# A change to a kernel

A Trainium2 kernel in raw Bass. Each change is traced through the code before it is run; then its result is given, and at the end why.

## The inputs

From the reference program:

~~~python
D_MODEL = 1024
BATCH = 1
SEQ = 256
DEPTH = 2
CONV_DIM = D_MODEL // 2
CONV_WIDTH = 31
POOL_WINDOWS = (2, 4, 8, 16)
N_POOL_GROUPS = len(POOL_WINDOWS)
POOL_DIM = D_MODEL // 2
POOL_GROUP_DIM = POOL_DIM // N_POOL_GROUPS
POOL_GROUP_OUT = D_MODEL // N_POOL_GROUPS
IN_SPLITS = (CONV_DIM, 2 * CONV_DIM, 2 * CONV_DIM + POOL_DIM, 2 * CONV_DIM + POOL_DIM + D_MODEL)
IN_COLS = 2 * CONV_DIM + POOL_DIM + 2 * D_MODEL
D_FF = 2816
N_EXPERTS = 8
TOP_K = 2
D_FF_EXPERT = 3584
RMS_EPS = 1e-6
LN_EPS = 1e-5
kernel_name = "hybrid_conv_pool_gated_moe_trunk"
_drawn_inputs = setup_inputs
def setup_inputs(seed: int = 0) -> dict:
    key = jax.random.key(seed)
    ks = iter(jax.random.split(key, 32))
    n_dense = (DEPTH + 1) // 2
    n_moe = DEPTH // 2
    f32 = jnp.float32
    def nrm(shape, scale):
        return jax.random.normal(next(ks), shape, f32) * scale
    def gain(shape):
        return 1.0 + 0.02 * jax.random.normal(next(ks), shape, f32)
    return {
        "x": nrm((BATCH, SEQ, D_MODEL), 1.0),
        "mix_norm": gain((DEPTH, D_MODEL)),
        "w_in": nrm((DEPTH, D_MODEL, IN_COLS), D_MODEL ** -0.5),
        "conv_dw": nrm((DEPTH, CONV_WIDTH, CONV_DIM), CONV_WIDTH ** -0.5),
        "conv_dw_b": nrm((DEPTH, CONV_DIM), 0.02),
        "conv_ln_g": gain((DEPTH, CONV_DIM)),
        "conv_ln_b": nrm((DEPTH, CONV_DIM), 0.02),
        "w_conv_out": nrm((DEPTH, CONV_DIM, D_MODEL), CONV_DIM ** -0.5),
        "w_pool": nrm((DEPTH, N_POOL_GROUPS, POOL_GROUP_DIM, POOL_GROUP_OUT), POOL_GROUP_DIM ** -0.5),
        "pool_scale": gain((DEPTH, D_MODEL)),
        "w_out": nrm((DEPTH, D_MODEL, D_MODEL), D_MODEL ** -0.5),
        "ffn_norm": gain((DEPTH, D_MODEL)),
        "dense_w_gate": nrm((n_dense, D_MODEL, D_FF), D_MODEL ** -0.5),
        "dense_w_up": nrm((n_dense, D_MODEL, D_FF), D_MODEL ** -0.5),
        "dense_w_down": nrm((n_dense, D_FF, D_MODEL), D_FF ** -0.5),
        "router_w": nrm((n_moe, D_MODEL, N_EXPERTS), D_MODEL ** -0.5),
        "moe_w_gate": nrm((n_moe, N_EXPERTS, D_MODEL, D_FF_EXPERT), D_MODEL ** -0.5),
        "moe_w_up": nrm((n_moe, N_EXPERTS, D_MODEL, D_FF_EXPERT), D_MODEL ** -0.5),
        "moe_w_down": nrm((n_moe, N_EXPERTS, D_FF_EXPERT, D_MODEL), D_FF_EXPERT ** -0.5),
        "final_norm": gain((D_MODEL,)),
    }
def setup_inputs(seed=0):
    import zlib
    import numpy as np
    out = dict(_drawn_inputs(seed))
    spreads = {}
    factors = {}
    for name, (base, spread) in spreads.items():
        noise = np.random.default_rng([zlib.crc32(name.encode()), seed]).standard_normal(out[name].shape)
        drawn = base * np.exp(spread * noise) if base else spread * noise
        out[name] = __import__('jax').numpy.asarray(drawn.astype(out[name].dtype))
    for name, factor in factors.items():
        out[name] = (out[name] * factor).astype(out[name].dtype)
    return out
~~~

## The kernel

This version passes the check below. Parts that the changes do not touch are left out, as marked.

~~~python
from contextlib import ExitStack
import numpy as np
import concourse.bass as bass
from concourse import mybir
ALU = mybir.AluOpType
ACT = mybir.ActivationFunctionType
AX_X = mybir.AxisListType.X
F32 = mybir.dt.float32
F32R = mybir.dt.float32r
I32 = mybir.dt.int32
P = 128
UNIT = 2048
RAW = 7
RMS_EPS, LN_EPS = 1e-6, 1e-5
SPLIT = 3
# ... lines 16 to 21 left out
    def at(self, sem, n):
        per = self.per_item.get(sem.name, 0)
        return n if self.item is None or not per else self.item * per + n
    def next(self, sem, step=1):
        self.n[sem.name] = self.n.get(sem.name, 0) + step
        return self.at(sem, self.n[sem.name])
def trunk_kernel(nc, x, mix_norm, w_in, conv_dw, conv_dw_b, conv_ln_g, conv_ln_b, w_conv_out, w_pool, pool_scale,
                 w_out, ffn_norm, dense_w_gate, dense_w_up, dense_w_down, router_w, moe_w_gate, moe_w_up,
                 moe_w_down, final_norm, out):
    _, S, D = x.shape
    L = w_in.shape[0]
    TAPS, CD = conv_dw.shape[1:]
    GROUPS, GD, GO = w_pool.shape[1:]
    FD = dense_w_gate.shape[2]
    E, _, FE = moe_w_gate.shape[1:]
    TB = S // P
    KD = D // P
    CC = CD // P
    N = 512
    PAD = TAPS - 1
# ... lines 42 to 49 stand in the diff
            first_of[c] = n
            continue
        fresh_one = first_of[c] if c not in last_add else None
        ADDS.append((c, fresh_one, n, last_add.get(c)))
# ... lines 54 to 60 stand in the diff
    k_rows = lambda w: w.rearrange("(k p) n -> p k n", p=P)
    def slab_units(w, c):
        return [(4, N, lambda j=j: k_rows(w)[:, 4 * j:4 * j + 4, c:c + N]) for j in range(2)]
    def row_units(w, r0, blocks):
# ... lines 65 to 77 stand in the diff
        units += [column_unit(w_conv_out[l], 0, c) for c in (0, N)]
        return units + [column_unit(w_out[l], k, c) for k in (0, 4) for c in (0, N)]
    def dense_units():
        g, u, d = dense_w_gate[0], dense_w_up[0], dense_w_down[0]
        units = []
        for c in range(DC):
            units += slab_units(g, c * N) + slab_units(u, c * N)
            if c:
                units += row_units(d, (c - 1) * 4, 4)
# ... lines 87 to 93 stand in the diff
    UI = FC * 6
# ... lines 95 to 98 left out
        units = []
# ... lines 100 to 112 left out
    seldom = [place for turn, place in enumerate(ring_order) if turn not in (0, 4)]
# ... lines 114 to 123 stand in the diff
        last_in[slot] = n
    for slot in range(PLACES):
# ... lines 126 to 130 left out
    with ExitStack() as ctx:
        def sb(name, shape, dt=F32):
            return ctx.enter_context(nc.sbuf_tensor(name, shape, dt))
        def sem(name):
            return ctx.enter_context(nc.semaphore(name))
        vecs = sb("vecs", [P, 56])
# ... lines 137 to 140 left out
        w_hi = sb("w_hi", [P, SPLIT, UNIT], F32R)
        w_lo = sb("w_lo", [P, SPLIT, UNIT], F32R)
        xs = sb("xs", [P, TB, D])
# ... lines 144 to 146 left out
        tokA = sb("tokA", [P, TB, N])
        tokP = sb("tokP", [P, TB, N])
        tap_prod = sb("tap_prod", [P, PRODS, S])
        conv = work[:, 0, :].rearrange("p (c t) -> p c t", c=CC)
# ... lines 151 to 160 left out
        ident = sb("ident", [P, P])
# ... lines 162 to 177 left out
        before = carve(P)
# ... lines 179 to 184 left out
        earlier = carve(E, E)
# ... lines 186 to 195 left out
        vec_rows = work[:, 0, 0:P]
        tap_rows = work[:, 0, P:3 * P].rearrange("p (l c) -> p l c", l=L)
# ... lines 198 to 202 left out
        act_hi = cT_hi[:, :].rearrange("p (b f t) -> p b f t", b=TB, f=4)
        act_lo = cT_lo[:, :].rearrange("p (b f t) -> p b f t", b=TB, f=4)
# ... lines 205 to 207 left out
        tokT_lo = dT_lo[:, :].rearrange("p (k t) -> p k t", k=KD)
# ... lines 209 to 214 stand in the diff
        vecs_landed, taps_landed, rw_landed = sem("vecs_landed"), sem("taps_landed"), sem("rw_landed")
        gain_landed, consts_ready, pool_step = sem("gain_landed"), sem("consts_ready"), sem("pool_step")
        vecT_done, vecs_ready = sem("vecT_done"), sem("vecs_ready")
# ... lines 218 to 223 stand in the diff
        sig_ready, u_ready, p_ready = sem("sig_ready"), sem("u_ready"), sem("p_ready")
        gates_ready, gate_p_scaled = sem("gates_ready"), sem("gate_p_scaled")
        uT_done, uT_ready, conv_step = sem("uT_done"), sem("uT_ready"), sem("conv_step")
        prod_ready, prod_added = sem("prod_ready"), sem("prod_added")
# ... lines 228 to 233 left out
        actT_landed, actT_hi, actT_ready = sem("actT_landed"), sem("actT_hi"), sem("actT_ready")
# ... lines 235 to 261 left out
        MIX0 = MixerBanks((6, 7), (4, 2), (0, 1), (5, 3))
        DENSE = DenseBanks(*MIX0.following())
        MIX1 = MixerBanks(*DENSE.following())
# ... lines 265 to 270 stand in the diff
        block = ctx.enter_context(nc.Block())
        @block.sync
# ... lines 273 to 282 stand in the diff
                    sp.wait_ge(unit_used, U0 - 2)
                dst = place[slot][:, 0:blocks * width].rearrange("p (k n) -> p k n", k=blocks)
                if isinstance(source, tuple):
# ... lines 286 to 306 stand in the diff
            with sp.Fori(1, E) as i:
# ... lines 308 to 413 left out
        def _(act):
            seen = Seen(PER_ITEM)
            unit = [0]
            def split_to(n):
                while unit[0] < n:
                    u = unit[0]
                    slot, landed, _ = where(u, seen.item is not None)
                    act.wait_ge(raw_landed[slot], seen.at(raw_landed[slot], landed))
                    if u >= SPLIT:
                        act.wait_ge(unit_used, seen.at(unit_used, u - SPLIT + 1))
                    width = unit_width(u)
                    act.activation(w_hi[:, u % SPLIT, 0:width], place[slot][:, 0:width], ACT.Copy).then_inc(hi_ready, 1)
                    unit[0] += 1
            def rstd(b):
                return small[:, 6 + b:7 + b]
# ... lines 429 to 441 stand in the diff
                while prods[0] < len(PRODUCTS) * l + n:
                    c, j = PRODUCTS[prods[0] - len(PRODUCTS) * l]
                    if prods[0] >= PRODS:
                        old_l, old = divmod(prods[0] - PRODS, len(PRODUCTS))
                        act.wait_ge(prod_added, len(ADDS) * old_l + PRODUCT_USED[old])
                    tap = taps[:, l, CC * j + c:CC * j + c + 1]
                    bias = vecs[:, V_CB + CC * l + c:V_CB + CC * l + c + 1] if j == 0 else 0.0
                    act.activation(tap_prod[:, prods[0] % PRODS, :], uT[:, c, j:j + S], ACT.Identity, scale=tap,
                                   bias=bias).then_inc(prod_ready, 1)
                    prods[0] += 1
            def gate_half(done, s, banks):
                dst, c = (gate_c, gate_p)[s // 2], (s % 2) * N
# ... lines 454 to 483 stand in the diff
                    act.activation(uT[:, 2 * i:2 * i + 2, PAD:], bank[M.u[i]][:, :].rearrange("p (c t) -> p c t", c=2),
                                   ACT.Copy).then_inc(uT_ready, 1)
# ... lines 486 to 491 left out
                if l == 0:
# ... lines 493 to 526 stand in the diff
                    act.activation(sq[:, 2 * i * S:2 * (i + 1) * S], work[:, 0, 2 * i * S:2 * (i + 1) * S],
# ... lines 528 to 554 left out
            def hidden_hi(n, dst):
                for b in range(TB):
# ... lines 557 to 569 stand in the diff
                split_to(g + 4)
# ... lines 571 to 577 left out
            for k in (0, 1, 4, 5):
                if k % 2 == 0:
                    act.wait_ge(xT_done, seen.next(xT_done, 1 if k == 0 else 2))
# ... lines 581 to 587 stand in the diff
            act.activation(logT[:, :], bank[0][0:E, 0:S], ACT.Copy).then_inc(logT_ready, 1)
# ... lines 589 to 647 left out
        def _(dve):
# ... lines 649 to 654 left out
                dve.wait_ge(dve_step, steps[0])
# ... lines 656 to 662 stand in the diff
                                      w_hi[:, u % SPLIT, 0:width].bitcast(F32), ALU.subtract).then_inc(lo_ready, 1)
                    unit[0] += 1
            def rstd(b):
                return small[:, 6 + b:7 + b]
# ... lines 667 to 679 stand in the diff
            def conv_step_of(ins, sum_):
                ins.then_inc(conv_step, 1)
# ... lines 682 to 706 stand in the diff
                    part = xs[:, b, h * N:(h + 1) * N]
                    dve.tensor_tensor(part, bank[banks[h][b]][:, :], part, ALU.add).then_inc(x_ready, 1)
            def all_of(unit):
                return lambda: dve.wait_ge(unit_used, seen.at(unit_used, unit))
            def normed_input(U, gain, banks, x_left, x_right):
                x_left()
                split_to(U + 2)
                operand(0, hT_of, hT_rest, gain, banks)
                x_right()
                split_to(U + 3)
# ... lines 717 to 758 stand in the diff
                    dve.tensor_tensor(part, part, bank[M.mean][:, 0:S].unsqueeze(1).to_broadcast([P, 2, S]),
                                      ALU.subtract).then_inc(centred, 1)
# ... lines 761 to 771 left out
                def activated_lo(c):
                    part = slice(c * S, (c + 1) * S)
                    dve.tensor_tensor(cT_lo[:, part], conv[:, c, :], cT_hi[:, part].bitcast(F32), ALU.subtract).then_inc(cT_ready, 1)
                for c in range(CC):
# ... lines 776 to 782 stand in the diff
                        part = gate_p[:, b, h * N:(h + 1) * N]
                        dve.tensor_tensor(part, bank[M.yp[b][h]][:, :], part, ALU.mult).then_inc(yp_merged, 1)
                def merge(h):
# ... lines 786 to 790 left out
                    for b in range(TB):
# ... lines 792 to 804 stand in the diff
                split_to(U + 22)
            def hidden_lo(n, hi, lo):
                for b in range(TB):
# ... lines 808 to 815 stand in the diff
# ... lines 816 to 836 left out
            mixer(1, V, MIX1, lambda: add_to_x(0, DENSE.out, left_half), lambda: add_to_x(1, DENSE.out, all_of(V)))
# ... lines 838 to 844 stand in the diff
# ... lines 845 to 857 left out
            def best(values, v, sel):
                step(dve.tensor_reduce(pair[:, v, :], values, AX_X, ALU.max))
                for b in range(TB):
                    ins = dve.scalar_tensor_tensor(route[:, CAND, b, :], values[:, b, :], pair[:, v, b:b + 1], rev[:, b, :],
# ... lines 862 to 897 left out
            for k in range(OVER):
                ins = dve.scalar_tensor_tensor(over_sel[:, k, :], over[:, 1, :], float(k), over[:, 0, :], ALU.is_equal, ALU.mult)
# ... lines 900 to 905 left out
            def overflow_sums(values):
                for k in range(OVER):
                    ins = dve.tensor_tensor(over_part[:, k, :, :], values, over_sel[:, k, :].unsqueeze(1).to_broadcast([P, TB, E]), ALU.mult)
# ... lines 909 to 986 left out
        def _(pe):
            seen = Seen(PER_ITEM)
            def product(dst, a_hi, a_lo, b_hi, b_lo, start, stop):
                nc.tensor.matmul(dst, a_hi, b_hi, start=start, stop=False)
                nc.tensor.matmul(dst, a_hi, b_lo, start=False, stop=False)
# ... lines 992 to 1002 stand in the diff
                                           w_hi[:, s, kk * N:(kk + 1) * N], w_lo[:, s, kk * N:(kk + 1) * N],
# ... lines 1004 to 1007 left out
                    if j == 0 and between is not None:
# ... lines 1009 to 1015 stand in the diff
# ... lines 1016 to 1020 left out
                    last.then_inc(unit_used, 1)
# ... lines 1022 to 1028 stand in the diff
                    if fresh is not None and b == 0:
                        pe.wait_ge(fresh, seen.next(fresh))
                    if amid is not None and n == after:
                        amid()
                    w = slice(kk * N, (kk + 1) * N)
                    last = product(bank[dst[b]][:, :], a_hi(k0 + kk, b), a_lo(k0 + kk, b), w_hi[:, s, w], w_lo[:, s, w],
                                   start and kk == 0, stop and kk == 3)
                last.then_inc(unit_used, 1)
            def transpose_half(source, banks, h):
                for k in range(4 * h, 4 * h + 4):
                    for b in range(TB):
                        last = nc.tensor.transpose(bank[banks[k // 2]][:, (k % 2) * S + b * P:(k % 2) * S + (b + 1) * P],
                                                   source[:, b, k * P:(k + 1) * P], ident[:, :])
                    if k % 2:
                        last.then_inc(xT_done, 1)
            def transpose_x(banks, h):
                pe.wait_ge(x_ready, seen.next(x_ready, TB))
# ... lines 1046 to 1052 stand in the diff
                    for b in range(TB):
                        last = nc.tensor.transpose(bank[banks[i]][:, (c % 2) * S + b * P:(c % 2) * S + (b + 1) * P],
# ... lines 1055 to 1068 left out
                return [bank[i][:, :] for i in pair]
# ... lines 1070 to 1075 stand in the diff
                pe.wait_ge(gates_ready, seen.next(gates_ready, TB))
                slab(U + 8, hT_hi, hT_lo, low)
                pe.wait_ge(gates_ready, seen.next(gates_ready, TB))
# ... lines 1079 to 1088 stand in the diff
                    for c in range(CC):
                        if c % 2 == 0:
                            pe.wait_ge(centred_sq, seen.next(centred_sq))
                        last = nc.tensor.matmul(bank[M.var][:, 0:S], mean_w[:, :], sq[:, c * S:(c + 1) * S], start=c == 0, stop=c == CC - 1)
# ... lines 1093 to 1099 stand in the diff
                    for g in range(GROUPS):
# ... lines 1101 to 1118 left out
            def hidden_transposes(blocks, n, banks):
                for b in range(blocks):
                    pe.wait_ge(act_ready, seen.next(act_ready))
                    for f in range(n):
                        last = nc.tensor.transpose(bank[banks[b]][:, f * P:(f + 1) * P], tokP[:, b, f * P:(f + 1) * P], ident[:, :])
                    last.then_inc(actT_landed, 1)
            hidden = lambda t: (lambda f, b: t[:, b, f, :])
            pe.wait_ge(vecs_landed, 16 * 5)
            pe.wait_ge(consts_ready, 1)
# ... lines 1128 to 1139 stand in the diff
            down = [(DENSE.out[0][b], DENSE.out[1][b]) for b in range(TB)]
            for c in range(DC + 1):
# ... lines 1142 to 1146 left out
                if c < DC:
                    if c:
                        pe.wait_ge(actT_ready, seen.next(actT_ready, TB))
                    slab(g + 2, hT_hi, hT_lo, high)
# ... lines 1151 to 1171 stand in the diff
            for k in range(KD):
# ... lines 1173 to 1274 left out
~~~

## The check

Each version is built for the chip and then run in the instruction-level simulator with its race detector on. The run must end, and the outputs must be finite and agree with the reference within bounds. A version can fail by a data race, a semaphore race, a deadlock, NaN or inf, wrong values, a read of memory that it has not written, or a refusal by the build. The simulator fills memory that was never written with NaN and refuses most reads of bytes that still belong to an earlier tile.

## Change 1, to the kernel above

~~~diff
--- before.py
+++ after.py
@@ -42,8 +42,15 @@
     WINDOWS = (2, 4, 8, 16)
     REACH = max(WINDOWS)
     PRODS = 6
-    DVE_CHUNKS, ACT_CHUNKS = (0, 2), (1, 3)
-    PRODUCTS = [(c, j) for c in ACT_CHUNKS for j in range(TAPS)]
+    SHARED = 15
+    PRODUCTS = [(1, j) for j in range(TAPS)] + [(3, j) for j in range(SHARED)]
+    DVE_TAPS = [(0, j) for j in range(TAPS)]
+    for j in range(TAPS):
+        DVE_TAPS.append((2, j))
+        if j % 2 and SHARED + j // 2 < TAPS:
+            DVE_TAPS.append((3, SHARED + j // 2))
+    DVE_TAPS.append((3, TAPS - 1))
+    assert sorted(PRODUCTS + DVE_TAPS) == [(c, j) for c in range(4) for j in range(TAPS)]
     ADDS, PRODUCT_USED, first_of, last_add = [], [0] * len(PRODUCTS), {}, {}
     for n, (c, j) in enumerate(PRODUCTS):
         if c not in first_of:
@@ -54,7 +61,7 @@
         last_add[c] = PRODUCT_USED[n] = len(ADDS)
         if fresh_one is not None:
             PRODUCT_USED[fresh_one] = len(ADDS)
-    CONV_STEPS = len(DVE_CHUNKS) * (TAPS + 1)
+    CONV_STEPS = len(DVE_TAPS) + 3
     FC = FE // N
     DC = FD // N
     assert (TB, KD, CC, GROUPS, FC, DC, FD - DC * N) == (2, 8, 4, 4, 7, 5, 256) and L == 2
@@ -65,13 +72,13 @@
         return [(2, D, lambda j=j: k_rows(w)[:, r0 + j:r0 + j + 2, :]) for j in range(0, blocks, 2)]
     def column_unit(w, k, c):
         return (4, N, lambda: k_rows(w)[:, k:k + 4, c:c + N])
-    def paired_units(w, c, d):
-        part = lambda j, c: k_rows(w)[:, 4 * j:4 * j + 4, c:c + N // 2]
-        return [(4, N, (lambda j=j: part(j, c), lambda j=j: part(j, d))) for j in range(2)]
+    def paired_units(w, c):
+        both = w[:, 0:2 * CD].rearrange("(k p) (s n) -> p k s n", p=P, s=2)
+        return [(4, N, lambda j=j: both[:, 4 * j:4 * j + 4, :, c:c + N // 2], 2) for j in range(2)]
     GATES = 3 * CD
     def mixer_units(l):
         w = w_in[l]
-        units = paired_units(w, CD, 0) + paired_units(w, CD + N // 2, N // 2)
+        units = paired_units(w, 0) + paired_units(w, N // 2)
         for c in (GATES, GATES + N, GATES + 2 * N, 2 * CD, GATES + 3 * N):
             units += slab_units(w, c)
         units.append((GROUPS, GO, lambda: w_pool[l].rearrange("g c o -> c g o")))
@@ -87,7 +94,7 @@
         half = [(4, N, (lambda j=j: k_rows(g)[:, 4 * j:4 * j + 4, DC * N:FD],
                         lambda j=j: k_rows(u)[:, 4 * j:4 * j + 4, DC * N:FD])) for j in range(2)]
         last = 4 * (DC - 1)
-        return units + half + [column_unit(d, last, 0)] + row_units(d, 4 * DC, 2) + [column_unit(d, last, N)]
+        return units + half + [column_unit(d, last, c) for c in (0, N)] + row_units(d, 4 * DC, 2)
     MIXER = 2 * 7 + 1 + 2 + 4
     STREAM = mixer_units(0) + dense_units() + mixer_units(1)
     U0 = len(STREAM)
@@ -114,10 +121,18 @@
     rest = [j for j in range(UI) if j not in OFTEN]
     assert len(rest) % len(seldom) == 0
     item_place = [ring_order[OFTEN[j]] if j in OFTEN else seldom[rest.index(j) % len(seldom)] for j in range(UI)]
+    FIRST, PIECES = 2, 4
+    def transfers(n):
+        if n < U0 and isinstance(STREAM[n][2], tuple):
+            return len(STREAM[n][2])
+        return STREAM[n][3] if n < U0 and len(STREAM[n]) == 4 else 1
+    def pieces(n):
+        return n + (PIECES - 1) * min(n, FIRST)
     place_of, landed_at, unit_before, so_far, last_in = [], [], [], [0] * PLACES, [None] * PLACES
     for n in range(U0 + 2 * UI):
         slot = n % RAW if n < U0 else item_place[(n - U0) % UI]
-        so_far[slot] += 32 if n < U0 and isinstance(STREAM[n][2], tuple) else 16
+        if n >= FIRST:
+            so_far[slot] += 16 * transfers(n)
         place_of.append(slot)
         landed_at.append(so_far[slot])
         unit_before.append(last_in[slot])
@@ -209,6 +224,7 @@
         place = [raw[:, i, :] for i in range(RAW)]
         place += [mix[:, 0:UNIT], gates[:, 1, :, :].rearrange("p a d -> p (a d)"), work[:, :, :].rearrange("p b d -> p (b d)")]
         bank = [ctx.enter_context(nc.psum_tensor(f"bank{i}", [P, N], F32)) for i in range(8)]
+        piece_landed = [sem(f"piece_landed{i}") for i in range(FIRST * PIECES)]
         raw_landed = [sem(f"raw_landed{i}") for i in range(PLACES)]
         hi_ready, lo_ready, unit_used = sem("hi_ready"), sem("lo_ready"), sem("unit_used")
         x_landed = [sem(f"x_landed{h}") for h in range(2)]
@@ -218,6 +234,7 @@
         tapsT_done, taps_ready = sem("tapsT_done"), sem("taps_ready")
         result_ready, out_stored = sem("result_ready"), sem("out_stored")
         sumsq_ready, meansq_ready, rstd_ready = sem("sumsq_ready"), sem("meansq_ready"), sem("rstd_ready")
+        first_xT_done = sem("first_xT_done")
         xn_ready, xT_done, hT_hi_ready, hT_ready = sem("xn_ready"), sem("xT_done"), sem("hT_hi_ready"), sem("hT_ready")
         x_ready, dve_step = sem("x_ready"), sem("dve_step")
         left_done = sem("left_done")
@@ -265,6 +282,10 @@
         R_LOW, R_HIGH, R_X0, R_X1 = MIX1.following()
         R_X = R_X0 + R_X1
         assert R_LOW == (0, 1) and R_HIGH == (4, 5) and set(R_X) == {2, 3, 6, 7}
+        def paired_blocks(banks):
+            return lambda k: bank[banks[k // 2]][:, (k % 2) * S:(k % 2 + 1) * S]
+        def spread_blocks(k):
+            return bank[MIX0.x[k % 4]][:, (k // 4) * S:(k // 4 + 1) * S]
         mT_hi = lambda k: (dT_hi, cT_hi)[k // 4][:, (k % 4) * S:(k % 4 + 1) * S]
         mT_lo = lambda k: (dT_lo, cT_lo)[k // 4][:, (k % 4) * S:(k % 4 + 1) * S]
         V_MIX, V_FFN, V_CB, V_LG, V_LB = 0, 16, 32, 40, 48
@@ -273,10 +294,10 @@
         def _(sp):
             seen = Seen(PER_ITEM)
             def load(n, unit):
-                blocks, width, source = unit
+                blocks, width, source = unit[:3]
                 slot, _, before = where(n, seen.item is not None)
                 if before is not None:
-                    sp.wait_ge(lo_ready, seen.at(lo_ready, before + 1))
+                    sp.wait_ge(lo_ready, seen.at(lo_ready, pieces(before + 1)))
                 elif slot == RAW + 2:
                     sp.wait_ge(logitsT_done, 1)
                 elif slot >= RAW:
@@ -286,21 +307,23 @@
                     half = width // 2
                     sp.dma_start(dst[:, :, 0:half], source[0]()).then_inc(raw_landed[slot], 16)
                     sp.dma_start(dst[:, :, half:], source[1]()).then_inc(raw_landed[slot], 16)
+                elif len(unit) == 4:
+                    dst = dst.rearrange("p k (s n) -> p k s n", s=unit[3])
+                    for i in range(unit[3]):
+                        sp.dma_start(dst[:, :, i, :], source()[:, :, i, :]).then_inc(raw_landed[slot], 16)
                 else:
                     sp.dma_start(dst, source()).then_inc(raw_landed[slot], 16)
+            def load_pieces(n, unit):
+                dst = place[n][:, :].rearrange("p (k s n) -> p k s n", k=PIECES, s=unit[3])
+                for k in range(PIECES):
+                    sp.dma_start(dst[:, k, :, :], unit[2]()[:, k, :, :]).then_inc(piece_landed[PIECES * n + k], 16)
             def load_x(h):
                 half = slice(h * N, (h + 1) * N)
                 sp.dma_start(xs[:, :, half], x[0].rearrange("(b p) d -> p b d", p=P)[:, :, half]).then_inc(x_landed[h], 16)
-            rows = 0
-            for v, per in ((mix_norm, KD), (ffn_norm, KD), (conv_dw_b, CC), (conv_ln_g, CC), (conv_ln_b, CC)):
-                sp.dma_start(vec_rows[rows:rows + L * per, :], v.rearrange("l (k p) -> (l k) p", p=P)).then_inc(vecs_landed, 16)
-                rows += L * per
-            load_x(0)
-            load(0, STREAM[0])
-            for l in range(L):
-                sp.dma_start(tap_rows[0:TAPS * CC, l, :], conv_dw[l].rearrange("j (c p) -> (j c) p", p=P)).then_inc(taps_landed, 16)
-            load_x(1)
-            for n, unit in enumerate(STREAM[1:], 1):
+            for n in range(FIRST):
+                load_x(n)
+                load_pieces(n, STREAM[n])
+            for n, unit in enumerate(STREAM[FIRST:], FIRST):
                 load(n, unit)
             for j, unit in enumerate(item_units(0)):
                 load(U0 + j, unit)
@@ -429,13 +452,14 @@
             def sum_of_squares(b):
                 act.activation(junk, xs[:, b, :], ACT.Square, accum_out=small[:, b:b + 1]).then_inc(sumsq_ready, 1)
                 act.wait_ge(sumsq_ready, seen.next(sumsq_ready))
+            def operand_block(k, dst, gain, block_of):
+                scale = 1.0 if gain is None else vecs[:, gain + k:gain + k + 1]
+                act.activation(dst(k), block_of(k), ACT.Copy, scale=scale).then_inc(hT_hi_ready, 1)
             def operand(h, dst, gain, banks):
                 for k in range(4 * h, 4 * h + 4):
                     if k % 2 == 0:
                         act.wait_ge(xT_done, seen.next(xT_done))
-                    scale = 1.0 if gain is None else vecs[:, gain + k:gain + k + 1]
-                    act.activation(dst(k), bank[banks[k // 2]][:, (k % 2) * S:(k % 2 + 1) * S], ACT.Copy,
-                                   scale=scale).then_inc(hT_hi_ready, 1)
+                    operand_block(k, dst, gain, paired_blocks(banks))
             hT_of = lambda k: hT_hi[:, k, :]
             prods = [0]
             def tap_products(l, n):
@@ -454,30 +478,44 @@
                 act.wait_ge(unit_used, seen.at(unit_used, done))
                 for b in range(TB):
                     act.activation(dst[:, b, c:c + N], bank[banks[b]][:, :], ACT.Sigmoid, scale=rstd(b)).then_inc(gates_ready, 1)
-            def normed_input(U, gain, banks, x_whole):
+            def normed_input(U, gain, banks):
                 split_to(U + 2)
                 operand(0, hT_of, gain, banks)
                 split_to(U + 3)
-                x_whole()
+                act.wait_ge(x_ready, seen.next(x_ready, 2 * TB))
                 sum_of_squares(0)
                 operand(1, hT_of, gain, banks)
                 sum_of_squares(1)
                 split_to(U + 4)
-            def x_added():
-                act.wait_ge(x_ready, seen.next(x_ready, 2 * TB))
-            def x_loaded():
-                for h in range(2):
-                    act.wait_ge(x_landed[h], 16)
+            def first_input():
+                act.wait_ge(vecT_done, 1)
+                act.activation(vecs[:, :], bank[MIX0.low[0]][:, 0:56], ACT.Copy).then_inc(vecs_ready, 1)
+                act.wait_ge(vecs_ready, 1)
+                for k in range(KD):
+                    act.wait_ge(first_xT_done, k + 1)
+                    operand_block(k, hT_of, V_MIX, spread_blocks)
+                    part = slice((k % PIECES) * N, (k % PIECES + 1) * N)
+                    act.wait_ge(piece_landed[k], 16)
+                    act.activation(w_hi[:, k // PIECES, part], place[k // PIECES][:, part], ACT.Copy).then_inc(hi_ready, 1)
+                unit[0] = FIRST
+                act.wait_ge(consts_ready, 1)
+                sum_of_squares(0)
+                split_to(3)
+                sum_of_squares(1)
                 for i in range(L):
                     act.wait_ge(tapsT_done, i + 1)
                     act.activation(taps[:, i, :], bank[MIX0.high[i]][:, 0:TAPS * CC], ACT.Copy).then_inc(taps_ready, 1)
+                split_to(4)
                 act.wait_ge(taps_ready, L)
             def mixer(l, U, M):
-                normed_input(U, V_MIX + KD * l, M.x, x_added if l else x_loaded)
+                if l:
+                    normed_input(U, V_MIX + KD * l, M.x)
+                else:
+                    first_input()
                 def sigmoid_of_b(i, banks):
                     act.wait_ge(unit_used, seen.at(unit_used, U + 2 + 2 * i))
                     for b in range(TB):
-                        act.activation(tokA[:, b, i * S:(i + 1) * S], bank[banks[b]][:, 0:S], ACT.Sigmoid,
+                        act.activation(tokA[:, b, i * S:(i + 1) * S], bank[banks[b]][:, S:2 * S], ACT.Sigmoid,
                                        scale=rstd(b)).then_inc(sig_ready, 1)
                 def u_columns(i):
                     act.wait_ge(uT_done, seen.next(uT_done))
@@ -493,34 +531,33 @@
                     act.dma_start(row_gain[:, :], pool_scale[0:1, :].to_broadcast([P, D])).then_inc(gain_landed, 16)
                     act.dma_start(rw[:, :, :], router_w[0].rearrange("(k p) e -> p k e", p=P)).then_inc(rw_landed, 16)
                 split_to(U + 6)
-                tap_products(l, 9)
+                tap_products(l, 8)
                 sigmoid_of_b(1, M.high)
                 split_to(U + 7)
                 u_columns(1)
                 tap_products(l, 11)
                 split_to(U + 8)
-                tap_products(l, 17)
+                tap_products(l, 15)
                 gate_half(U + 6, 0, M.low)
                 split_to(U + 9)
-                tap_products(l, 21)
+                tap_products(l, 20)
                 split_to(U + 10)
-                tap_products(l, 28)
+                tap_products(l, 24)
                 gate_half(U + 8, 1, M.high)
                 split_to(U + 11)
-                tap_products(l, 32)
+                tap_products(l, 29)
                 split_to(U + 12)
-                tap_products(l, 39)
+                tap_products(l, 33)
                 gate_half(U + 10, 2, M.low)
                 split_to(U + 13)
-                tap_products(l, 43)
+                tap_products(l, 38)
                 split_to(U + 14)
-                tap_products(l, 50)
+                tap_products(l, 42)
                 act.wait_ge(unit_used, seen.at(unit_used, U + 12))
                 for b in range(TB):
                     act.activation(tokP[:, b, :], bank[M.high[b]][:, :], ACT.Copy, scale=rstd(b)).then_inc(p_ready, 1)
-                tap_products(l, 56)
+                tap_products(l, 46)
                 split_to(U + 15)
-                tap_products(l, len(PRODUCTS))
                 split_to(U + 16)
                 for i in range(2):
                     act.wait_ge(centred, seen.next(centred))
@@ -557,13 +594,15 @@
                     act.wait_ge(actT_landed, seen.next(actT_landed))
                     act.activation(dst[:, b, 0:n, :], bank[DENSE.high[b]][:, 0:n * P].rearrange("p (f t) -> p f t", f=n),
                                    ACT.Copy).then_inc(actT_hi, 1)
-            act.wait_ge(vecT_done, 1)
-            act.activation(vecs[:, :], bank[MIX0.low[0]][:, 0:56], ACT.Copy).then_inc(vecs_ready, 1)
-            act.wait_ge(vecs_ready, 1)
-            act.wait_ge(consts_ready, 1)
+            rows = 0
+            for v, per in ((mix_norm, KD), (ffn_norm, KD), (conv_dw_b, CC), (conv_ln_g, CC), (conv_ln_b, CC)):
+                act.dma_start(vec_rows[rows:rows + L * per, :], v.rearrange("l (k p) -> (l k) p", p=P)).then_inc(vecs_landed, 16)
+                rows += L * per
+            for l in range(L):
+                act.dma_start(tap_rows[0:TAPS * CC, l, :], conv_dw[l].rearrange("j (c p) -> (j c) p", p=P)).then_inc(taps_landed, 16)
             mixer(0, 0, MIX0)
             U = MIXER
-            normed_input(U, V_FFN, DENSE.x, x_added)
+            normed_input(U, V_FFN, DENSE.x)
             act.wait_ge(rstd_ready, seen.next(rstd_ready))
             for c in range(DC + 1):
                 g = U + max(0, 6 * c - 2)
@@ -581,7 +620,7 @@
                 g = V_FFN + KD + k
                 act.activation(hT[:, k, :], bank[R_X[k // 2]][:, (k % 2) * S:(k % 2 + 1) * S], ACT.Copy,
                                scale=vecs[:, g:g + 1]).then_inc(routerT_act, 1)
-            x_added()
+            act.wait_ge(x_ready, seen.next(x_ready, 2 * TB))
             for b in range(TB):
                 sum_of_squares(b)
             act.wait_ge(logitsT_done, 1)
@@ -656,7 +695,7 @@
             def split_to(n):
                 while unit[0] < n:
                     u = unit[0]
-                    dve.wait_ge(hi_ready, seen.at(hi_ready, u + 1))
+                    dve.wait_ge(hi_ready, seen.at(hi_ready, pieces(u + 1)))
                     width = unit_width(u)
                     slot, _, _ = where(u, seen.item is not None)
                     dve.tensor_tensor(w_lo[:, u % SPLIT, 0:width], place[slot][:, 0:width],
@@ -667,13 +706,14 @@
             def mean_squares():
                 dve.wait_ge(sumsq_ready, seen.next(sumsq_ready, TB))
                 dve.tensor_scalar(small[:, 2:4], small[:, 0:2], 1.0 / D, RMS_EPS, ALU.mult, ALU.add).then_inc(meansq_ready, 1)
+            def operand_block(k, hi, lo, gain, block_of):
+                scale = 1.0 if gain is None else vecs[:, gain + k:gain + k + 1]
+                dve.scalar_tensor_tensor(lo(k), block_of(k), scale, hi(k).bitcast(F32), ALU.mult, ALU.subtract).then_inc(hT_ready, 1)
             def operand(h, hi, lo, gain, banks):
                 for k in range(4 * h, 4 * h + 4):
                     if k % 2 == 0:
                         dve.wait_ge(hT_hi_ready, seen.next(hT_hi_ready, 2))
-                    src = bank[banks[k // 2]][:, (k % 2) * S:(k % 2 + 1) * S]
-                    scale = 1.0 if gain is None else vecs[:, gain + k:gain + k + 1]
-                    dve.scalar_tensor_tensor(lo(k), src, scale, hi(k).bitcast(F32), ALU.mult, ALU.subtract).then_inc(hT_ready, 1)
+                    operand_block(k, hi, lo, gain, paired_blocks(banks))
             hT_of, hT_rest = (lambda k: hT_hi[:, k, :]), (lambda k: hT_lo[:, k, :])
             conv_steps = [0]
             last_step = {}
@@ -682,25 +722,30 @@
                 conv_steps[0] += 1
                 last_step[sum_] = conv_steps[0]
             def conv_tap(l, c, j, M):
-                part = j % 2
+                part = j % 2 if c != 3 else 0
                 tap = taps[:, l, CC * j + c:CC * j + c + 1]
                 src = uT[:, c, j:j + S]
-                sum_ = bank[M.acc[c // 2]][:, part * S:(part + 1) * S]
-                if j > 1:
+                sum_ = bank[M.u[1]][:, S:2 * S] if c == 3 else bank[M.acc[c // 2]][:, part * S:(part + 1) * S]
+                first = j == SHARED if c == 3 else j < 2
+                if not first:
                     dve.wait_ge(conv_step, last_step[c, part])
                 if j == 0:
                     bias = vecs[:, V_CB + CC * l + c:V_CB + CC * l + c + 1]
                     ins = dve.tensor_scalar(sum_, src, tap, bias, ALU.mult, ALU.add)
-                elif j == 1:
+                elif first:
                     ins = dve.tensor_scalar(sum_, src, tap, None, ALU.mult)
                 else:
-                    dst = sum_ if j < TAPS - 1 else conv[:, c, :]
+                    dst = conv[:, c, :] if j == TAPS - 1 and c != 3 else sum_
                     ins = dve.scalar_tensor_tensor(dst, src, tap, sum_, ALU.mult, ALU.add)
                 conv_step_of(ins, (c, part))
-                if j == TAPS - 1:
-                    odd = bank[M.acc[c // 2]][:, S:2 * S]
-                    dve.wait_ge(conv_step, last_step[c, 0])
-                    conv_step_of(dve.tensor_tensor(conv[:, c, :], odd, conv[:, c, :], ALU.add), (c, 0))
+            def join_sums(l, c, M):
+                dve.wait_ge(conv_step, last_step[c, 0])
+                if c == 3:
+                    dve.wait_ge(prod_added, len(ADDS) * l + last_add[c])
+                    rest = bank[M.u[1]][:, S:2 * S]
+                else:
+                    rest = bank[M.acc[c // 2]][:, S:2 * S]
+                conv_step_of(dve.tensor_tensor(conv[:, c, :], rest, conv[:, c, :], ALU.add), (c, 0))
             def add_to_x(h, banks, finished):
                 finished()
                 for b in range(TB):
@@ -717,42 +762,61 @@
                 operand(1, hT_of, hT_rest, gain, banks)
                 mean_squares()
                 split_to(U + 4)
-            def mixer(l, U, M, x_left, x_right):
-                normed_input(U, V_MIX + KD * l, M.x, x_left, x_right)
+            def first_input():
+                dve.wait_ge(vecs_ready, 1)
+                for k in range(KD):
+                    dve.wait_ge(hT_hi_ready, seen.next(hT_hi_ready))
+                    operand_block(k, hT_of, hT_rest, V_MIX, spread_blocks)
+                    part = slice((k % PIECES) * N, (k % PIECES + 1) * N)
+                    dve.wait_ge(hi_ready, k + 1)
+                    dve.tensor_tensor(w_lo[:, k // PIECES, part], place[k // PIECES][:, part],
+                                      w_hi[:, k // PIECES, part].bitcast(F32), ALU.subtract).then_inc(lo_ready, 1)
+                unit[0] = FIRST
+                split_to(3)
+                mean_squares()
+                split_to(4)
+            def mixer(l, U, M, x_left=None, x_right=None):
+                if l:
+                    normed_input(U, V_MIX + KD * l, M.x, x_left, x_right)
+                else:
+                    first_input()
                 dve.wait_ge(rstd_ready, seen.next(rstd_ready))
                 def u_rows(i, banks):
                     dve.wait_ge(unit_used, seen.at(unit_used, U + 2 + 2 * i))
                     for b in range(TB):
                         dve.wait_ge(sig_ready, seen.next(sig_ready))
                         part = tokA[:, b, i * S:(i + 1) * S]
-                        dve.scalar_tensor_tensor(part, bank[banks[b]][:, S:2 * S], rstd(b), part, ALU.mult, ALU.mult).then_inc(u_ready, 1)
-                tap_list = [(c, j) for c in DVE_CHUNKS for j in range(TAPS)]
+                        dve.scalar_tensor_tensor(part, bank[banks[b]][:, 0:S], rstd(b), part, ALU.mult, ALU.mult).then_inc(u_ready, 1)
                 done = [0]
                 def conv_taps(n):
                     while done[0] < n:
-                        conv_tap(l, *tap_list[done[0]], M)
+                        c, j = DVE_TAPS[done[0]]
+                        conv_tap(l, c, j, M)
+                        if j == TAPS - 1 and c != 3:
+                            join_sums(l, c, M)
                         done[0] += 1
                 u_rows(0, M.low)
                 split_to(U + 5)
                 dve.wait_ge(uT_ready, seen.next(uT_ready))
                 dve.wait_ge(taps_ready, L)
-                conv_taps(8)
+                conv_taps(10)
                 split_to(U + 6)
-                conv_taps(11)
+                conv_taps(13)
                 u_rows(1, M.high)
                 split_to(U + 7)
-                conv_taps(17)
+                conv_taps(21)
                 split_to(U + 8)
-                conv_taps(24)
+                conv_taps(29)
                 split_to(U + 9)
                 conv_taps(31)
                 dve.wait_ge(uT_ready, seen.next(uT_ready))
+                conv_taps(37)
                 for i in range(4):
                     split_to(U + 10 + i)
-                    conv_taps(38 + 7 * i)
+                    conv_taps(45 + 8 * i)
                 split_to(U + 14)
-                conv_taps(len(tap_list))
-                split_to(U + 15)
+                conv_taps(len(DVE_TAPS))
+                join_sums(l, 3, M)
                 dve.wait_ge(mean_done, seen.next(mean_done))
                 for i in range(2):
                     part = conv[:, 2 * i:2 * i + 2, :]
@@ -776,7 +840,6 @@
                     dve.wait_ge(silu_conv, seen.next(silu_conv))
                     step(dve.tensor_copy(cT_hi[:, c * S:(c + 1) * S], conv[:, c, :]))
                     activated_lo(c)
-                dve.wait_ge(unit_used, seen.at(unit_used, U + 15))
                 def gated_pool(h):
                     dve.wait_ge(gate_p_scaled, seen.next(gate_p_scaled, TB))
                     for b in range(TB):
@@ -792,13 +855,14 @@
                         part = slice(h * N, (h + 1) * N)
                         dve.wait_ge(yc_gated, seen.next(yc_gated))
                         dve.tensor_tensor(gate_c[:, b, part], gate_c[:, b, part], gate_p[:, b, part], ALU.add).then_inc(merged_ready, 1)
+                split_to(U + 17)
+                dve.wait_ge(unit_used, seen.at(unit_used, U + 15))
                 gated_pool(0)
-                split_to(U + 17)
-                gated_pool(1)
                 split_to(U + 18)
                 merge(0)
+                gated_pool(1)
+                operand(0, mT_hi, mT_lo, None, M.merged)
                 split_to(U + 19)
-                operand(0, mT_hi, mT_lo, None, M.merged)
                 merge(1)
                 split_to(U + 20)
                 operand(1, mT_hi, mT_lo, None, M.merged)
@@ -808,8 +872,7 @@
                     dve.wait_ge(actT_hi, seen.next(actT_hi))
                     dve.tensor_tensor(lo[:, b, 0:n, :], bank[DENSE.high[b]][:, 0:n * P].rearrange("p (f t) -> p f t", f=n),
                                       hi[:, b, 0:n, :].bitcast(F32), ALU.subtract).then_inc(actT_ready, 1)
-            dve.wait_ge(vecs_ready, 1)
-            mixer(0, 0, MIX0, lambda: None, lambda: None)
+            mixer(0, 0, MIX0)
             U = MIXER
             normed_input(U, V_FFN, DENSE.x, lambda: add_to_x(0, MIX0.out, all_of(U - 1)),
                          lambda: add_to_x(1, MIX0.out, all_of(U)))
@@ -838,7 +901,7 @@
             add_to_x(0, MIX1.out, all_of(U0 - 1))
             def router_operand(k):
                 if k % 2 == 0:
-                    dve.wait_ge(xT_done, (2 * L + 1) * KD // 2 + k // 2 + 1)
+                    dve.wait_ge(xT_done, 2 * L * KD // 2 + k // 2 + 1)
                 g = V_FFN + KD + k
                 dve.tensor_scalar(hT[:, k, :], bank[R_X[k // 2]][:, (k % 2) * S:(k % 2 + 1) * S], vecs[:, g:g + 1], None,
                                   ALU.mult).then_inc(routerT_dve, 1)
@@ -992,11 +1055,14 @@
                 return nc.tensor.matmul(dst, a_lo, b_hi, start=False, stop=stop)
             def slab(U, a_hi, a_lo, banks, fresh=None, amid=None, between=None):
                 for j in range(2):
-                    pe.wait_ge(lo_ready, seen.at(lo_ready, U + j + 1))
+                    if U:
+                        pe.wait_ge(lo_ready, seen.at(lo_ready, pieces(U + j + 1)))
                     s = (U + j) % SPLIT
                     for b, dst in enumerate(banks):
                         for kk in range(4):
                             k = 4 * j + kk
+                            if U == 0 and b == 0:
+                                pe.wait_ge(lo_ready, k + 1)
                             if fresh is not None and b == 0:
                                 pe.wait_ge(fresh, seen.next(fresh))
                             last = product(dst, a_hi[:, k, b * P:(b + 1) * P], a_lo[:, k, b * P:(b + 1) * P],
@@ -1009,7 +1075,7 @@
                         between()
             def rows(U, units, a_hi, a_lo, dst, start, stop, between=None):
                 for j in range(units):
-                    pe.wait_ge(lo_ready, seen.at(lo_ready, U + j + 1))
+                    pe.wait_ge(lo_ready, seen.at(lo_ready, pieces(U + j + 1)))
                     s = (U + j) % SPLIT
                     for b in range(len(dst)):
                         for kk in range(2):
@@ -1022,7 +1088,7 @@
                     if j == 0 and between is not None:
                         between()
             def column_rows(U, k0, a_hi, a_lo, dst, start, stop, fresh=None, amid=None, after=6):
-                pe.wait_ge(lo_ready, seen.at(lo_ready, U + 1))
+                pe.wait_ge(lo_ready, seen.at(lo_ready, pieces(U + 1)))
                 s = U % SPLIT
                 steps = [(b, kk) for b in range(TB) for kk in range(4)]
                 for n, (b, kk) in enumerate(steps):
@@ -1046,7 +1112,10 @@
                 transpose_half(xs, banks, h)
             def transpose_loaded(h):
                 pe.wait_ge(x_landed[h], 16)
-                transpose_half(xs, MIX0.x, h)
+                for k in range(4 * h, 4 * h + 4):
+                    for b in range(TB):
+                        last = nc.tensor.transpose(spread_blocks(k)[:, b * P:(b + 1) * P], xs[:, b, k * P:(k + 1) * P], ident[:, :])
+                    last.then_inc(first_xT_done, 1)
             def transpose_u(i, banks):
                 pe.wait_ge(u_ready, seen.next(u_ready, TB))
                 for c in (2 * i, 2 * i + 1):
@@ -1070,6 +1139,7 @@
             def mixer(l, U, M, x_right, next_left):
                 low, high = whole(M.low), whole(M.high)
                 slab(U, hT_hi, hT_lo, low, fresh=hT_ready, amid=x_right)
+                pe.wait_ge(taps_ready, L)
                 slab(U + 2, hT_hi, hT_lo, high, amid=lambda: transpose_u(0, M.u))
                 slab(U + 4, hT_hi, hT_lo, low, amid=lambda: transpose_u(1, M.u))
                 slab(U + 6, hT_hi, hT_lo, high)
@@ -1079,10 +1149,10 @@
                 slab(U + 10, hT_hi, hT_lo, high)
                 def statistics():
                     for c in range(CC):
-                        if c in ACT_CHUNKS:
+                        if c == 1:
                             pe.wait_ge(prod_added, len(ADDS) * l + last_add[c])
                         else:
-                            pe.wait_ge(conv_step, CONV_STEPS * l + (TAPS + 1) * (c // 2 + 1))
+                            pe.wait_ge(conv_step, CONV_STEPS * l + {0: TAPS + 1, 2: CONV_STEPS - 1, 3: CONV_STEPS}[c])
                         last = nc.tensor.matmul(bank[M.mean][:, 0:S], mean_w[:, :], conv[:, c, :], start=c == 0, stop=c == CC - 1)
                     last.then_inc(mean_done, 1)
                     pool_windows(M.pooled)
@@ -1093,7 +1163,7 @@
                     last.then_inc(var_done, 1)
                 pe.wait_ge(gates_ready, seen.next(gates_ready, TB))
                 slab(U + 12, hT_hi, hT_lo, low, between=statistics)
-                pe.wait_ge(lo_ready, seen.at(lo_ready, U + 15))
+                pe.wait_ge(lo_ready, seen.at(lo_ready, pieces(U + 15)))
                 pe.wait_ge(dT_ready, seen.next(dT_ready, 2))
                 s = (U + 14) % SPLIT
                 for b in reversed(range(TB)):
@@ -1128,12 +1198,11 @@
             nc.tensor.transpose(bank[MIX0.low[0]][:, 0:56], vec_rows[0:56, :], ident[0:56, 0:56]).then_inc(vecT_done, 1)
             pe.wait_ge(vecs_ready, 1)
             transpose_loaded(0)
-            pe.wait_ge(taps_landed, 16 * L)
-            for i in range(L):
-                nc.tensor.transpose(bank[MIX0.high[i]][:, 0:124], tap_rows[0:124, i, :], ident[0:124, 0:124]).then_inc(tapsT_done, 1)
             def first_right():
                 transpose_loaded(1)
-                pe.wait_ge(taps_ready, L)
+                pe.wait_ge(taps_landed, 16 * L)
+                for i in range(L):
+                    nc.tensor.transpose(bank[MIX0.high[i]][:, 0:124], tap_rows[0:124, i, :], ident[0:124, 0:124]).then_inc(tapsT_done, 1)
             mixer(0, 0, MIX0, first_right, lambda: transpose_x(DENSE.x, 0))
             U = MIXER
             low, high = whole(DENSE.low), whole(DENSE.high)
@@ -1151,21 +1220,24 @@
                     if c:
                         rows(g + 4, 2, hidden(act_hi), hidden(act_lo), down, c == 1, False)
             pe.wait_ge(actT_ready, seen.next(actT_ready, TB))
-            column_rows(U + 30, 0, hidden(act_hi), hidden(act_lo), DENSE.out[0], False, False,
-                        amid=lambda: hidden_transposes(TB, 2, DENSE.high), after=4)
-            pe.wait_ge(actT_ready, seen.next(actT_ready, TB))
-            pe.wait_ge(lo_ready, seen.at(lo_ready, U + 32))
-            for h in range(2):
+            column_rows(U + 30, 0, hidden(act_hi), hidden(act_lo), DENSE.out[0], False, False)
+            hidden_transposes(TB, 2, DENSE.high)
+            def last_rows(h):
+                s = (U + 32) % SPLIT
                 for b in range(TB):
                     for kk in range(2):
-                        s, w = (U + 31) % SPLIT, slice(kk * D + h * N, kk * D + (h + 1) * N)
+                        w = slice(kk * D + h * N, kk * D + (h + 1) * N)
                         last = product(bank[DENSE.out[h][b]][:, :], late_hi[:, b, kk, :], late_lo[:, b, kk, :],
-                                       w_hi[:, s, w], w_lo[:, s, w], False, (h, kk) == (0, 1))
-                if h == 0:
-                    last.then_inc(left_done, 1)
-            last.then_inc(unit_used, 1)
-            column_rows(U + 32, 0, hidden(act_hi), hidden(act_lo), DENSE.out[1], False, True,
-                        amid=lambda: transpose_x(MIX1.x, 0))
+                                       w_hi[:, s, w], w_lo[:, s, w], False, kk == 1)
+                    if h == 1 and b == 0:
+                        transpose_x(MIX1.x, 0)
+                return last
+            def last_left_rows():
+                pe.wait_ge(actT_ready, seen.next(actT_ready, TB))
+                pe.wait_ge(lo_ready, seen.at(lo_ready, pieces(U + 33)))
+                last_rows(0).then_inc(left_done, 1)
+            column_rows(U + 31, 0, hidden(act_hi), hidden(act_lo), DENSE.out[1], False, False, amid=last_left_rows, after=4)
+            last_rows(1).then_inc(unit_used, 1)
             mixer(1, MIXER + 33, MIX1, lambda: transpose_x(MIX1.x, 1), lambda: transpose_x(R_X, 0))
             low = whole(R_LOW)
             pe.wait_ge(rw_landed, 16)
~~~

### Trace

1. The hunks, in order.
- Products and taps: ACT/GpSimd take chunk 1 and taps 0..14 of chunk 3; DVE takes chunks 0, 2 and taps 15..30 of chunk 3. `CONV_STEPS` changes.
- `paired_units`: one 4-D source, columns swapped, tuple of four.
- Dense tail: both column units, then the row unit.
- `transfers`, `pieces`, `piece_landed`: units 0 and 1 arrive in four pieces each.
- `first_xT_done`, `spread_blocks`: new layout of the first transposes.
- SP loads: vector and tap DMAs move to ACT's queue.
- ACT and DVE: `first_input`, new tap schedule, `join_sums` in `bank[M.u[1]]`.
- DVE mixer tail reordered; router's `xT_done` count lowered.
- PE: piece waits, tap transposes moved into `first_right`, dense tail rewritten.

2. Tap lists. `DVE_TAPS` has (0,0..30) at places 0..30, then (2,0), (2,1), (3,15), (2,2), (2,3), (3,16) and so on. For j = 29, 15+14 = 29, so (3,29) follows (2,29); then (2,30) and (3,30). Length 31+31+16 = 78, so `CONV_STEPS` = 81 with three joins. Chunk 0 ends at step 32 with its join. Chunk 2's join is step 79, (3,30) is 80, `join_sums(l, 3, M)` is 81. PE waits 32, 80 and 81. The 80 is one late, which is safe.

3. Products: 31 + 15 = 46; ADDS: 30 + 14 = 44, so `last_add[1]` = 30 and `last_add[3]` = 44. The last ACT call is `tap_products(l, 46)`, which is all of them; the removed call is not missed. In `join_sums`, `prod_added` 44*l+44 orders GpSimd's `conv[:, 3, :]` before DVE's read-modify-write. For even chunks, part 0's last step is j = 30, after the odd j = 29 on the same counter.

4. Does DVE overwrite u columns still unread? Chunk 3's sum is `bank[M.u[1]][:, S:2 * S]`, which held transposed chunk 3. `conv_taps(31)` stops at (0,30); then DVE takes the second `uT_ready`, raised by ACT's copy out of that bank. Tap (3,15) follows. Each instruction has one PSUM tensor input, fp32, which the Trainium skill's PSUM page permits. Whether `M.mean` is that same bank stands in left-out `MixerBanks`: the mean matmul for chunk 0 may start while DVE still accumulates chunk 3. This remains open.

5. Column swap. With `s=2`, s = 0 is columns c.., s = 1 is 512+c... The sigmoid now reads `S:2 * S` and `u_rows` reads `0:S`: values at 0.., gate at 512.., as before with the halves exchanged. Each unit still makes two 16-counts, and `transfers` returns 2 from `STREAM[n][3]`. `load` unpacks `unit[:3]`. `unit_width` is left out.

6. Pieces. `pieces(1)` = 4, `pieces(2)` = 8, `pieces(3)` = 9, `pieces(n)` = n+6 afterwards. In `first_input` hi and lo rise to 8; then `unit[0] = FIRST`. Unit 2 raises to 9, matched by DVE's `pieces(u + 1)`. Unit 7 reuses slot 0 with wait `pieces(1)` = 4. PE for U == 0 waits `lo_ready` k+1 for k = 0..7. Units 0 and 1 never touch `raw_landed`, and the `n >= FIRST` guard matches.

7. First transposes. k = 0..3 fill columns 0:S of four banks, k = 4..7 columns S:2S of the same four. Can PE write half 1 while ACT or DVE reads half 0 of that bank, the collision the skill's PSUM page describes? `first_right` is slab's `amid`. PE waits `fresh` for k = 0..3 in b = 0 of j = 0; four `hT_ready` mean DVE, and before it ACT, has read all four. The `amid` call line is among the left-out ones; called after the b = 0 products, this closes. Within a half each k has its own bank.

8. Is there a wait cycle at the start? ACT's k = 4 needs `first_xT_done` 5, from `first_right`, which needs only x, taps and k = 0..3. ACT then runs `sum_of_squares(0)`, unit 2, `sum_of_squares(1)`, and waits `tapsT_done`, which `first_right` raises. `split_to(4)` needs `unit_used` 1. PE waits `taps_ready` before writing `high`, so the taps are copied out first. vecs leave `low[0]` before `vecs_ready`. No cycle.

9. Earlier `sum_of_squares` came after `tapsT_done`; now it precedes it. Its target `junk` is defined in left-out lines; an overlap with `tap_rows` in `work[:, 0, P:3 * P]` would be a race. Nothing printed shows one. Its read of `xs` is ordered through `first_xT_done` 8, behind PE's two `x_landed` waits.

10. Counts. Removing the first four `xT_done` leaves 4 merged + 4 ffn + 4 mixer 1 + 4 merged = 16 before the router; `2 * L * KD // 2` = 16. DVE takes `hT_hi_ready` one by one, 8 in all.

11. Dense tail. Units: 4 + 4*6 + 2 = 30, so columns are U+30 and U+31, rows U+32. The three occupy the three split slots; unit U+32 needs `unit_used` U+30, met after the half units. `last_left_rows`, inside U+31, waits `pieces(U + 33)`. On DVE, `x_left()` waits for the left half before the next mixer's `split_to(U + 2)`, so DVE must split U+32 in its dense code first; that code is left out. Previously unit U+32 was only needed after `left_done`, so this is a new demand. An ordinary split of the whole stage before V would satisfy it.

12. The sums: `out[0]` gets U+30 and `last_rows(0)` before `left_done`; `out[1]` gets U+31 and `last_rows(1)`, stop at kk = 1. `transpose_x(MIX1.x, 0)` after b = 0 waits `x_ready`, fed by `left_done` already raised. The returned `last` is b = 1's product, so `unit_used` U+33 means all done.

13. DVE mixer tail. `split_to(U + 15)` is gone; unit U+14 is split at the latest in `split_to(U + 17)`. PE needs it only after slab U+12, whose statistics need DVE's centring, done earlier. Unit U+16's hi needs `unit_used` U+14, which that slab gives. The wait for `unit_used` U+15 follows the split, so no self-wait. `gated_pool(1)` after `merge(0)` keeps it before `operand(0)`; PE's matching lines are left out.

14. Forecast. Every printed count closes. The riskiest new access is chunk 3's sum in `bank[M.u[1]]`, closed against the copy by DVE's second `uT_ready` wait; its remaining risk is hidden bank naming. Next come a deadlock over unit U+32 in the dense tail and a race over `junk`, neither shown by a printed line. A pass is the likeliest result.

Verdict before the run: it passes the check (chance of passing: 70 in 100).

### Result

The version passed the check. It also gave the right result on a Trainium2 chip.

## Why change 1 passed

A near version failed with a data race:

~~~text
PsumBankConflict: PSUM bank conflict (core 0): DVE READ(bank0) and the earlier Activation READ(bank0) both use PSUM bank 0, partitions 0-31, and nothing orders them: the earlier instruction is Activation instruction #11 and engine DVE is only synchronized with Activation instructions through #9.
Prior Instruction I-1343 : ACT Activation out=[dt.float32r@hT_hi_set+256:[[2048, 128], [1, 256]]] in=[dt.float32@bank0_set+256:[[512, 128], [1, 256]], 0, dt.float32@vecs_set+1:[[56, 128], [1, 1]], 0] func=ActivationFunctionType.Copy  update:S[hT_hi_ready]++1
[cut]
~~~

From that version to this one (the hunks that bear on the fault; 2 others are left out):

~~~diff
--- before.py
+++ after.py
@@ -282,4 +283,8 @@
         R_X = R_X0 + R_X1
         assert R_LOW == (0, 1) and R_HIGH == (4, 5) and set(R_X) == {2, 3, 6, 7}
+        def paired_blocks(banks):
+            return lambda k: bank[banks[k // 2]][:, (k % 2) * S:(k % 2 + 1) * S]
+        def spread_blocks(k):
+            return bank[MIX0.x[k % 4]][:, (k // 4) * S:(k // 4 + 1) * S]
         mT_hi = lambda k: (dT_hi, cT_hi)[k // 4][:, (k % 4) * S:(k % 4 + 1) * S]
         mT_lo = lambda k: (dT_lo, cT_lo)[k // 4][:, (k % 4) * S:(k % 4 + 1) * S]
@@ -448,13 +453,12 @@
                 act.activation(junk, xs[:, b, :], ACT.Square, accum_out=small[:, b:b + 1]).then_inc(sumsq_ready, 1)
                 act.wait_ge(sumsq_ready, seen.next(sumsq_ready))
-            def operand_block(k, dst, gain, banks):
-                if k % 2 == 0:
-                    act.wait_ge(xT_done, seen.next(xT_done))
+            def operand_block(k, dst, gain, block_of):
                 scale = 1.0 if gain is None else vecs[:, gain + k:gain + k + 1]
-                act.activation(dst(k), bank[banks[k // 2]][:, (k % 2) * S:(k % 2 + 1) * S], ACT.Copy,
-                               scale=scale).then_inc(hT_hi_ready, 1)
+                act.activation(dst(k), block_of(k), ACT.Copy, scale=scale).then_inc(hT_hi_ready, 1)
             def operand(h, dst, gain, banks):
                 for k in range(4 * h, 4 * h + 4):
-                    operand_block(k, dst, gain, banks)
+                    if k % 2 == 0:
+                        act.wait_ge(xT_done, seen.next(xT_done))
+                    operand_block(k, dst, gain, paired_blocks(banks))
             hT_of = lambda k: hT_hi[:, k, :]
             prods = [0]
@@ -489,5 +493,6 @@
                 act.wait_ge(vecs_ready, 1)
                 for k in range(KD):
-                    operand_block(k, hT_of, V_MIX, MIX0.x)
+                    act.wait_ge(first_xT_done, k + 1)
+                    operand_block(k, hT_of, V_MIX, spread_blocks)
                     part = slice((k % PIECES) * N, (k % PIECES + 1) * N)
                     act.wait_ge(piece_landed[k], 16)
@@ -702,13 +707,12 @@
                 dve.wait_ge(sumsq_ready, seen.next(sumsq_ready, TB))
                 dve.tensor_scalar(small[:, 2:4], small[:, 0:2], 1.0 / D, RMS_EPS, ALU.mult, ALU.add).then_inc(meansq_ready, 1)
-            def operand_block(k, hi, lo, gain, banks):
-                src = bank[banks[k // 2]][:, (k % 2) * S:(k % 2 + 1) * S]
+            def operand_block(k, hi, lo, gain, block_of):
                 scale = 1.0 if gain is None else vecs[:, gain + k:gain + k + 1]
-                dve.scalar_tensor_tensor(lo(k), src, scale, hi(k).bitcast(F32), ALU.mult, ALU.subtract).then_inc(hT_ready, 1)
+                dve.scalar_tensor_tensor(lo(k), block_of(k), scale, hi(k).bitcast(F32), ALU.mult, ALU.subtract).then_inc(hT_ready, 1)
             def operand(h, hi, lo, gain, banks):
                 for k in range(4 * h, 4 * h + 4):
                     if k % 2 == 0:
                         dve.wait_ge(hT_hi_ready, seen.next(hT_hi_ready, 2))
-                    operand_block(k, hi, lo, gain, banks)
+                    operand_block(k, hi, lo, gain, paired_blocks(banks))
             hT_of, hT_rest = (lambda k: hT_hi[:, k, :]), (lambda k: hT_lo[:, k, :])
             conv_steps = [0]
@@ -763,5 +767,5 @@
                 for k in range(KD):
                     dve.wait_ge(hT_hi_ready, seen.next(hT_hi_ready))
-                    operand_block(k, hT_of, hT_rest, V_MIX, MIX0.x)
+                    operand_block(k, hT_of, hT_rest, V_MIX, spread_blocks)
                     part = slice((k % PIECES) * N, (k % PIECES + 1) * N)
                     dve.wait_ge(hi_ready, k + 1)
@@ -1109,5 +1113,8 @@
             def transpose_loaded(h):
                 pe.wait_ge(x_landed[h], 16)
-                transpose_half(xs, MIX0.x, h)
+                for k in range(4 * h, 4 * h + 4):
+                    for b in range(TB):
+                        last = nc.tensor.transpose(spread_blocks(k)[:, b * P:(b + 1) * P], xs[:, b, k * P:(k + 1) * P], ident[:, :])
+                    last.then_inc(first_xT_done, 1)
             def transpose_u(i, banks):
                 pe.wait_ge(u_ready, seen.next(u_ready, TB))
~~~

The place that could break is the first transposes. `first_input` lets DVE follow ACT one block at a time: DVE waits for a single `hT_hi_ready` before reading block k, while ACT goes on to block k+1.

In the near version both read `bank[banks[k // 2]]`, so blocks 0 and 1 shared a bank. The printed ACT instruction I-1343 reads `bank0_set+256` with `vecs_set+1`, which is k = 1. DVE had been synchronized only through ACT #9, while that instruction is #11. The DVE instruction is cut off; likely it is the block 0 read.

The PSUM page gives the rule: ScalarE and VectorE reads of one bank and quadrant collide, disjoint columns included.

The passing version uses `bank[MIX0.x[k % 4]]`, so neighbouring blocks lie in different banks. A bank is met again at k + 4. ACT then waits `first_xT_done, k + 1`, and PE writes those blocks in `first_right`, behind the `fresh=hT_ready` waits for blocks 0 to 3. The `amid` call that places `first_right` is not printed. The other `operand` calls keep paired banks: there ACT raises both blocks of a bank before DVE's wait for 2 lets it read.

The trace in hindsight. The forecast was right. Step 7 decided it: "Within a half each k has its own bank", plus the `hT_ready` gate between halves. It asked only about PE writing beside a reader; the near run failed on ACT and DVE both reading, which the same sentence excludes.

Step 4 is false in "Each instruction has one PSUM tensor input": tap (3,15) is a `tensor_scalar` on `uT` and has none.

Step 5 is too broad in "Each unit still makes two 16-counts": units 0 and 1 go through `load_pieces`, which issues four DMAs, each raising its own `piece_landed` by 16.

The counts 78, 81, 46, 44, 16 and 30 recompute.

Step 14 named chunk 3's sum as riskiest, but the near version broke at the first transposes. Steps 4, 7, 9, 11 and 13 rested on left-out lines. The pass settles that `M.mean`, `junk` and unit U+32 cause no failure in the run.

To carry over. When a change makes VectorE follow ScalarE block by block instead of in groups, check that every block ScalarE can read before it is ordered behind VectorE's read is in another PSUM bank or quadrant, because two unordered reads of one bank and quadrant also collide.
